# A change to a kernel

A Trainium2 kernel in raw Bass. Each change is traced through the code before it is run; then its result is given, and at the end why.

## The inputs

From the reference program:

~~~python
D_MODEL = 2048
BATCH = 1
SEQ = 256
DEPTH = 1
MLA_HEADS = 8
MLA_NOPE = 128
MLA_ROPE = 64
MLA_V = 128
KV_RANK = 512
ROPE_THETA = 10000.0
MLA_WIDTH = MLA_HEADS * MLA_V
DIFF_HEADS = 8
DIFF_QK = 64
DIFF_V = 2 * DIFF_QK
DIFF_WIDTH = DIFF_HEADS * DIFF_V
Q_BLOCK = 128
EPS = 1e-6
NEG_INF = -1e30
SPLITS = (
    MLA_HEADS * (MLA_NOPE + MLA_ROPE),
    KV_RANK,
    MLA_ROPE,
    DIFF_HEADS * 2 * DIFF_QK,
    DIFF_HEADS * 2 * DIFF_QK,
    DIFF_WIDTH,
    MLA_WIDTH,
    DIFF_WIDTH,
    D_MODEL,
    D_MODEL,
)
IN_WIDTH = sum(SPLITS)
kernel_name = "hybrid_mla_diffattn_gated_block"
_drawn_inputs = setup_inputs
def setup_inputs(seed: int = 0) -> dict:
    key = jax.random.key(seed)
    ks = jax.random.split(key, 20)
    f32 = jnp.float32
    def w(k, shape, fan_in, mult=1.0):
        return jax.random.normal(k, shape, f32) * (mult * fan_in ** -0.5)
    def gain(k, shape):
        return 1.0 + 0.02 * jax.random.normal(k, shape, f32)
    x = jax.random.normal(ks[0], (BATCH, SEQ, D_MODEL), f32)
    c = jax.random.normal(ks[1], (BATCH, D_MODEL), f32)
    positions = jnp.broadcast_to(jnp.arange(SEQ, dtype=jnp.int32)[None, :], (BATCH, SEQ))
    return {
        "x": x,
        "c": c,
        "positions": positions,
        "w_ada": w(ks[2], (DEPTH, D_MODEL, 3 * D_MODEL), D_MODEL, 0.2),
        "b_ada": 0.01 * jax.random.normal(ks[3], (DEPTH, 3 * D_MODEL), f32),
        "g_pre": gain(ks[4], (DEPTH, D_MODEL)),
        "w_in": w(ks[5], (DEPTH, D_MODEL, IN_WIDTH), D_MODEL),
        "g_kv": gain(ks[6], (DEPTH, KV_RANK)),
        "w_ukv": w(ks[7], (DEPTH, KV_RANK, MLA_HEADS * (MLA_NOPE + MLA_V)), KV_RANK),
        "lambda_q1": 0.1 * jax.random.normal(ks[8], (DEPTH, DIFF_QK), f32),
        "lambda_k1": 0.1 * jax.random.normal(ks[9], (DEPTH, DIFF_QK), f32),
        "lambda_q2": 0.1 * jax.random.normal(ks[10], (DEPTH, DIFF_QK), f32),
        "lambda_k2": 0.1 * jax.random.normal(ks[11], (DEPTH, DIFF_QK), f32),
        "g_subln": gain(ks[12], (DEPTH, DIFF_V)),
        "w_o_mla": w(ks[13], (DEPTH, MLA_WIDTH, D_MODEL), MLA_WIDTH),
        "w_o_diff": w(ks[14], (DEPTH, DIFF_WIDTH, D_MODEL), DIFF_WIDTH),
        "w_out": w(ks[15], (DEPTH, D_MODEL, D_MODEL), D_MODEL),
        "g_post": gain(ks[16], (DEPTH, D_MODEL)),
    }
def setup_inputs(seed=0):
    import zlib
    import numpy as np
    out = dict(_drawn_inputs(seed))
    spreads = {}
    factors = {'b_ada': 4.638,
     'g_pre': 8.0,
     'g_kv': 8.0,
     'lambda_q1': 3.606,
     'lambda_k1': 193.784,
     'lambda_q2': 200.0,
     'g_subln': 143.095,
     'g_post': 80.458,
     'lambda_k2': 3.066}
    for name, (base, spread) in spreads.items():
        noise = np.random.default_rng([zlib.crc32(name.encode()), seed]).standard_normal(out[name].shape)
        drawn = base * np.exp(spread * noise) if base else spread * noise
        out[name] = __import__('jax').numpy.asarray(drawn.astype(out[name].dtype))
    for name, factor in factors.items():
        out[name] = (out[name] * factor).astype(out[name].dtype)
    return out
~~~

## The kernel

This version passes the check below. Parts that the changes do not touch are left out, as marked.

~~~python
from contextlib import ExitStack
import math
import concourse.bass as bass
from concourse import mybir
F32 = mybir.dt.float32
F32R = mybir.dt.float32r
BF16 = mybir.dt.bfloat16
I32 = mybir.dt.int32
ALU = mybir.AluOpType
ACT = mybir.ActivationFunctionType
AX_X = mybir.AxisListType.X
P = 128
D = 2048
SEQ = 256
TOK = SEQ // P
KT = D // P
CH = 512
HEADS = 8
NOPE = 128
ROPE = 64
HALF = ROPE // 2
QH = NOPE + ROPE
RANK = 512
# ... lines 24 to 26 left out
MLA_SCALE = (NOPE + ROPE) ** -0.5
DIFF_SCALE = DQK ** -0.5
LAMBDA_INIT = 0.8 - 0.6 * math.exp(-0.3 * 0)
SLOPES = [2.0 ** (-8.0 * (h + 1) / HEADS) for h in range(HEADS)]
ROPE_FREQ = [10000.0 ** (-i / HALF) for i in range(HALF)]
RING = 4
PIECE = 1024
KEYS = P + SEQ
C_Q, C_CKV, C_KR = 0, 1536, 2048
C_QD, C_KD, C_VD, C_GM, C_GD, C_MM, C_MD = 2112, 3136, 4160, 5184, 6208, 7232, 9280
V_SHIFT, V_SCALE, V_GPRE, V_C, V_GKV, V_GSUB = 0, 16, 32, 48, 64, 68
NVEC = 69
# ... lines 39 to 43 left out
def make_jobs():
# ... lines 45 to 48 left out
    for n in range(4):
        jobs += [("mm", n), ("wom", n)]
    for n in range(4):
# ... lines 52 to 66 stand in the diff
OUT_PARTS = [(t, part) for t in range(TOK) for part in (slice(0, D // 4), slice(D // 4, D // 2), slice(D // 2, D))]
LAST_GROUP = 3
PIECES_OF = {"kr": 1, "ukv": 2, "wom": 4, "wod": 4}
def hybrid_block(nc, x, c, positions, w_ada, b_ada, g_pre, w_in, g_kv, w_ukv,
                 lambda_q1, lambda_k1, lambda_q2, lambda_k2, g_subln,
                 w_o_mla, w_o_diff, w_out, g_post, out):
    pieces = []
# ... lines 74 to 93 stand in the diff
        done = EARLY_PAIRS.get((kind, n), 0)
        m = PIECES_OF.get(kind, KT // 2) - done
# ... lines 96 to 117 left out
    with ExitStack() as ctx:
        KB = 1024
        at = [16512]
        def room(size):
            at[0] += size
            return at[0] - size
        def sb(name, shape, dt, offset=None):
            size = 4 if dt != BF16 else 2
            for s in shape[1:]:
                size *= s
# ... lines 128 to 133 stand in the diff
        r_h_hi, r_h_lo, r_o_hi, r_o_lo = room(16 * KB), room(16 * KB), room(16 * KB), room(16 * KB)
        r_a, r_b, r_c = room(32 * KB), room(24 * KB), room(16 * KB)
        h_hi = sb("h_hi", [P, KT, SEQ], F32R, r_h_hi)
        h_lo = sb("h_lo", [P, KT, SEQ], F32R, r_h_lo)
        yg = sb("yg", [P, TOK, D], F32, r_h_hi)
# ... lines 139 to 145 stand in the diff
        rot_a = sb("rot_a", [P, HEADS, HALF], F32, r_o_hi + 6 * KB)
        rot_b = sb("rot_b", [P, HEADS, HALF], F32, r_o_hi + 7 * KB)
# ... lines 148 to 153 left out
        v_mla = sb("v_mla", [P, TOK, HEADS, NOPE], F32, r_a + 20 * KB)
        krT_half = sb("krT_half", [P, 2, SEQ], F32, r_a + 30 * KB)
# ... lines 156 to 168 stand in the diff
        kdT = sb("kdT", [P, HEADS, SEQ], F32, r_b + 8 * KB)
        v_diff = sb("v_diff", [P, TOK, HEADS * P], F32, r_b + 16 * KB)
        ada_ring = sb("ada_ring", [P, RING, 2, 2, 2 * P], F32, r_c)
# ... lines 172 to 175 left out
        stage = sb("stage", [P, TOK, CH], F32)
        tmp = sb("tmp", [P, CH], F32)
        ada_acc = sb("ada_acc", [P, 2, CH], F32)
        r_p = room(2 * 2 * KEYS * 4 + KEYS * 4 + TOK * P * 4)
        probs = sb("probs", [P, 2, 2, KEYS], F32, r_p)
# ... lines 181 to 192 stand in the diff
        cos = sb("cos", [P, TOK, HALF], F32)
        sin = sb("sin", [P, TOK, HALF], F32)
        pos_q = sb("pos_q", [P, TOK], I32)
        pos_qf = sb("pos_qf", [P, TOK], F32)
        mod_gain = sb("mod_gain", [P, KT], F32)
        mod_shift = sb("mod_shift", [P, KT], F32)
        gain_tmp = sb("gain_tmp", [P, 2], F32)
        NR = 3 + HEADS
        R_X, R_CKV, R_HEAD, R_Y = 0, 1, 2, 2 + HEADS
        sumsq = sb("sumsq", [P, NR, TOK], F32)
        variance = sb("variance", [P, NR, TOK], F32)
        rstd = sb("rstd", [P, NR, TOK], F32)
# ... lines 205 to 211 left out
        lam_dot = sb("lam_dot", [P, 2], F32)
        lam_exp = sb("lam_exp", [P, 2], F32)
        lam = sb("lam", [P, 1], F32)
        assert at[0] <= 229368, at[0]
        ps = ctx.enter_context(nc.psum_tensor("ps", [P, 8, CH], F32))
        def sem(name):
            return ctx.enter_context(nc.semaphore(name))
        raw_in = [sem(f"raw_in{i}") for i in range(RING)]
        ada_in = [sem(f"ada_in{i}") for i in range(RING)]
# ... lines 221 to 235 stand in the diff
        lam_dots, lam_exps = sem("lam_dots"), sem("lam_exps")
# ... lines 237 to 253 left out
        y_sums, root_ready = sem("y_sums"), sem("root_ready")
# ... lines 255 to 261 stand in the diff
        dve_step, pool_step = sem("dve_step"), sem("pool_step")
# ... lines 263 to 267 left out
        def wait_acc_read(eng, a):
            if a in by_dve:
                eng.wait_ge(acc_read_dve, by_dve.index(a) + 1)
            elif pieces[start[a]][1] == "wout":
                eng.wait_ge(yg_ready, TOK * (pieces[start[a]][2] + 1))
# ... lines 273 to 276 left out
        mla_at = [(MLA0 + 4 * h, MLA0 + 4 * h + 3, MLA0 + 4 * h + 5, MLA0 + 4 * h + 7) for h in range(HEADS)]
        diff_at = [(DIFF0 + 5 * h, DIFF0 + 5 * h + 6, DIFF0 + 5 * h + 8, DIFF0 + 5 * h + 11) for h in range(HEADS)]
        G_QN, G_CKV, G_QR, G_KR, G_KN, G_D = 0, 4, 6, 8, 9, 13
# ... lines 280 to 298 stand in the diff
        gate_sum_at = [gate_end[n] + (n > 0) for n in range(4)]
        @block.sync
# ... lines 301 to 317 stand in the diff
                                 w_ada[0, 2 * q * P:2 * (q + 1) * P, col:col + 2 * P]
                                 .rearrange("(t p) n -> p t n", p=P)).then_inc(ada_in[n % RING], 16)
            def load_gate(n, i):
                k = n * (KT // 2) + i
                if k >= 2:
                    sp.wait_ge(gate_used, k - 1)
                    sp.wait_ge(gate_used_pool, k - 1)
                else:
                    sp.wait_ge(pv_done, HEADS)
# ... lines 327 to 330 left out
            def load_bias_gain(n):
# ... lines 332 to 337 left out
                sp.dma_start(bias_gain[:, 1, :], g_post[0, n * CH:(n + 1) * CH]
                             .partition_broadcast(P)).then_inc(bias_in, 16)
            for q in range(KT // 2):
                load_ada(0, q)
            for p, (a, kind, n, i, first, last) in enumerate(pieces):
                for j, q in ada_before.get(p, ()):
                    load_ada(j, q)
                if p >= RING:
                    sp.wait_ge(lo_done, p - RING + 1)
# ... lines 347 to 358 stand in the diff
                        load_bias_gain(k // (KT // 2))
                if kind == "wout" and n == 0 and i == 0:
                    sp.wait_ge(piece_used, last_piece("md", 3) + 1)
                    for t in range(TOK):
                        sp.dma_start(x_again[:, t, :], x[0, t * P:(t + 1) * P, :]).then_inc(x_again_in, 16)
            for k, (t, part) in enumerate(OUT_PARTS):
                sp.wait_ge(out_ready, k + 1)
                sp.dma_start(out[0, t * P:(t + 1) * P, part], yg[:, t, part]).then_inc(out_done, 16)
            sp.wait_ge(out_done, 16 * len(OUT_PARTS))
        @block.gpsimd
        def _(pool):
# ... lines 370 to 401 left out
            def add_odd_rows(ring, cc, fresh, used, count):
                if fresh:
                    nc.gpsimd.tensor_scalar(ada_acc[:, 1, :], ring, cc, None, ALU.mult).then_inc(used, 1)
                else:
                    products[0] += 1
                    nc.gpsimd.tensor_scalar(ring, ring, cc, None, ALU.mult).then_inc(odd_products, 1)
# ... lines 408 to 421 stand in the diff
                pool.wait_ge(head_sq, h + 1)
                nc.gpsimd.tensor_scalar(in_range[:, :], sumsq[:, k, :], SQ_LIMIT, SQ_SCALE, ALU.is_lt, ALU.mult)
                nc.gpsimd.tensor_scalar(variance[:, k, :], sumsq[:, k, :], 1.0 / P, EPS * SQ_SCALE ** 2,
                                        ALU.mult, ALU.add).then_inc(var_ready, 1)
# ... lines 426 to 428 left out
                nc.gpsimd.tensor_tensor(rstd[:, k, :], variance[:, k, :], in_range[:, :], ALU.mult).then_inc(rstd_ready, 1)
                pool.wait_ge(rstd_ready, k + 1)
# ... lines 431 to 436 stand in the diff
                             i == 0, gate_used_pool, k + 1)
            work = [(place, 0, lambda k=parts[0]: odd_gate_rows(k)) for place, parts in gate_parts_at.items()]
# ... lines 439 to 483 left out
        def copy_kr(eng):
            eng.wait_ge(kr_turned, 1)
            act.copy(kr_tok[:, :, :], ps[:, 7, 0:TOK * ROPE].rearrange("p (t n) -> p t n", t=TOK)).then_inc(kr_ready, 1)
        def act_silu(n):
            def run(eng):
# ... lines 489 to 495 stand in the diff
                               ACT.Silu).then_inc(silu_ready, 1)
# ... lines 497 to 500 left out
        def act_early(v):
            def run(eng):
                eng.wait_ge(piece_used, visit_end[v] + 1)
# ... lines 504 to 535 left out
        def act_ckv_hi(eng):
# ... lines 537 to 544 left out
            act.copy(ckv_signal[:, 0:1], cols[:, 0:1]).then_inc(tr_copied, 2)
# ... lines 546 to 551 stand in the diff
                        eng.wait_ge(pT_made, m - 1)
                    for b, (lo, hi) in enumerate(((0, P), (P, KEYS))):
                        ins = act.activation(probs[:, m % 2, 0, lo:hi], ps[:, 4, lo:hi], ACT.Exp,
                                             bias=neg_max[:, m % 2, b:b + 1], scale=MLA_SCALE,
                                             accum_out=sums[:, m % 2, b:b + 1])
                else:
                    for b, (lo, hi) in enumerate(((0, P), (P, KEYS))):
                        for w in range(2):
                            s = 2 * b + w
                            ins = act.activation(probs[:, m % 2, w, lo:hi], probs[:, m % 2, w, lo:hi], ACT.Exp,
                                                 bias=neg_max[:, m % 2, s:s + 1], scale=DIFF_SCALE,
                                                 accum_out=sums[:, m % 2, s:s + 1])
# ... lines 564 to 572 left out
        def act_o_hi(m):
            def run(eng):
                eng.wait_ge(oT_made, m + 1)
                scale = 1.0 if m < HEADS else cols[:, NVEC:NVEC + 1]
# ... lines 577 to 603 left out
        for v, visit in enumerate(VISITS):
# ... lines 605 to 612 left out
        for k, (kind, n) in enumerate((("qd", 0), ("qd", 1), ("kd", 0), ("kd", 1))):
# ... lines 614 to 628 left out
        for k, (kind, n) in enumerate((("qd", 0), ("qd", 1), ("kd", 0), ("kd", 1))):
# ... lines 630 to 660 left out
        for n in range(4):
# ... lines 662 to 699 stand in the diff
            steps[0] += 1
            ins.then_inc(dve_step, 1)
            eng.wait_ge(dve_step, steps[0])
# ... lines 703 to 715 left out
        def q_rope(t):
            def run(eng):
# ... lines 718 to 720 left out
                src = q_tok[:, t, :].rearrange("p (h d) -> p h d", d=QH)[:, :, NOPE:QH]
# ... lines 722 to 884 left out
        def dve_m_lo(n):
            def run(eng):
                eng.wait_ge(m_hi_ready, n + 1)
                dve.tensor_tensor(m_lo[:, 4 * n:4 * n + 4, :].rearrange("p (b k) s -> p b (k s)", b=2), ps[:, 4:6, :],
# ... lines 889 to 901 stand in the diff
                n, i = k // (KT // 2), k % (KT // 2)
# ... lines 903 to 909 stand in the diff
            def run(eng):
                eng.wait_ge(gate_used, (n + 1) * (KT // 2))
                eng.wait_ge(gate_used_pool, (n + 1) * (KT // 2))
                dve.tensor_tensor(ada_acc[:, 0, :], ada_acc[:, 0, :], ada_acc[:, 1, :], ALU.add).then_inc(gate_joined, 1)
# ... lines 914 to 942 left out
        for v, visit in enumerate(VISITS):
# ... lines 944 to 970 left out
        for p, parts in gate_parts_at.items():
            for k in parts:
# ... lines 973 to 997 stand in the diff
                dve.tensor_tensor(mod_shift[:, k:k + 2], ps[:, 6, 0:2], cols[:, V_SHIFT + k:V_SHIFT + k + 2], ALU.add)
                link(eng, dve.scalar_tensor_tensor(out=gain_tmp[:, 0:2], in0=ps[:, 6, 2:4], scalar=1.0,
                                                   in1=cols[:, V_SCALE + k:V_SCALE + k + 2],
# ... lines 1001 to 1022 stand in the diff
                for t in range(TOK):
                    link(eng, dve.tensor_scalar(ang[:, t * HALF:(t + 1) * HALF], freq[:, :], pos_qf[:, t:t + 1], None,
                                                ALU.mult))
                def turns(dst, src, turn):
                    link(eng, dve.tensor_scalar(dst, src, 1.0 / turn, ROUND_MAGIC, ALU.mult, ALU.add))
                    link(eng, dve.tensor_scalar(dst, dst, ROUND_MAGIC, None, ALU.subtract))
                def less(dst, k, part, src):
                    link(eng, dve.scalar_tensor_tensor(out=dst, in0=k, scalar=-part, in1=src, op0=ALU.mult, op1=ALU.add))
                turns(k_, ang, BIG_TURN)
                less(ang, k_, BIG_PARTS[0], ang)
                less(ang, k_, BIG_PARTS[1], ang)
                link(eng, dve.tensor_scalar(r_, k_, -BIG_PARTS[2], None, ALU.mult))
                link(eng, dve.tensor_tensor(s_, ang, r_, ALU.add))
                turns(k_, s_, 2.0 * math.pi)
                less(ang, k_, TURN_PARTS[0], ang)
                less(ang, k_, TURN_PARTS[1], ang)
                link(eng, dve.tensor_tensor(ang, ang, r_, ALU.add))
                less(ang, k_, TURN_PARTS[2], ang)
                link(eng, dve.tensor_scalar(s_, ang, 3.1415925, -3.1415925, ALU.min, ALU.max))
                link(eng, dve.tensor_scalar(c_, s_, -1.0, None, ALU.mult))
                link(eng, dve.tensor_tensor(c_, c_, s_, ALU.max))
                link(eng, dve.tensor_scalar(c_, c_, -1.0, math.pi / 2, ALU.mult, ALU.add))
                dve.memset(gain_tmp[:, 0:1], 0.0).then_inc(angles_ready, 1)
                eng.wait_ge(lam_ld, 64)
                link(eng, dve.tensor_tensor(lam_prod[:, 0, :], lam_in[:, 0, :], lam_in[:, 1, :], ALU.mult))
                link(eng, dve.tensor_tensor(lam_prod[:, 1, :], lam_in[:, 2, :], lam_in[:, 3, :], ALU.mult))
# ... lines 1049 to 1054 stand in the diff
                    link(eng, dve.tensor_scalar(d_, tmp[:, 0:n], pos_qf[:, t:t + 1], None, ALU.subtract))
                    link(eng, dve.tensor_scalar(n_, d_, -1.0, None, ALU.mult))
# ... lines 1057 to 1086 stand in the diff
                eng.wait_ge(yg_ready, 3 * TOK + t + 1)
                eng.wait_ge(y_root, t + 1)
                for tile, part in OUT_PARTS:
                    if tile == t:
                        dve.scalar_tensor_tensor(out=yg[:, t, part], in0=yg[:, t, part], scalar=rstd[:, R_Y, t:t + 1],
                                                 in1=x_again[:, t, part], op0=ALU.mult,
                                                 op1=ALU.add).then_inc(out_ready, 1)
        @block.tensor
# ... lines 1095 to 1115 stand in the diff
                bank = group_bank(g)
                if g == G_QN:
                    pe.wait_ge(acc_read_act, 3)
                    pe.wait_ge(early_read, len(VISITS))
                if g == G_QN + 3:
                    pe.wait_ge(kr_ready, 1)
                if g == G_QR:
                    pe.wait_ge(lo_done, PH1 + 6 + 1)
# ... lines 1124 to 1243 left out
                pe_after[gate_sum_at[n]].append(lambda n=n: gate_sum(n))
# ... lines 1245 to 1273 stand in the diff
                if kind == "wom" and n == 0 and first:
# ... lines 1275 to 1346 left out
~~~

## The check

Each version is built for the chip and then run in the instruction-level simulator with its race detector on. The run must end, and the outputs must be finite and agree with the reference within bounds. A version can fail by a data race, a semaphore race, a deadlock, NaN or inf, wrong values, a read of memory that it has not written, or a refusal by the build. The simulator fills memory that was never written with NaN and refuses most reads of bytes that still belong to an earlier tile.

## Change 1, to the kernel above

~~~diff
--- before.py
+++ after.py
@@ -52,15 +52,17 @@
         jobs += [("md", n), ("wod", n)]
     jobs += [("wout", n) for n in range(4)]
     return jobs
-VISITS = [
-    (1, ("vd", 0), (0, 1)), (1, ("vd", 1), (0, 1)),
-    (2, ("gate", 3), (0, 1, 2)), (2, ("gate", 1), (0, 1, 2)),
-    (3, ("gate", 2), (0, 1, 2, 3)), (3, ("ckv", 0), (0, 1, 2, 3)),
-    (4, ("gate", 0), (0, 1, 2, 3, 4)), (4, ("vd", 0), (2, 3, 4)),
-    (5, ("vd", 1), (2, 3, 4, 5)), (5, ("gate", 3), (3, 4, 5)),
-    (6, ("gate", 1), (3, 4, 5, 6)), (6, ("gate", 2), (4, 5, 6)),
-    (7, ("ckv", 0), (4, 5, 6, 7)), (7, ("gate", 0), (5, 6, 7)),
+PERIODS = [
+    [0, (("vd", 0), (0,)), 1, (("vd", 1), (0,)), 2, (("gate", 0), (0,))],
+    [0, (("gate", 1), (0, 1)), 1, (("gate", 2), (0, 1)), 2],
+    [(("gate", 3), (0, 1, 2)), 0, (("vd", 0), (1, 2)), 1, 2],
+    [(("ckv", 0), (0, 1, 2, 3)), 0, (("vd", 1), (1, 2, 3)), 1, 2],
+    [(("gate", 0), (1, 2, 3, 4)), 0, (("gate", 1), (2, 3, 4)), 1, 2],
+    [(("gate", 2), (2, 3, 4, 5)), 0, (("gate", 3), (3, 4, 5)), 1, 2],
+    [(("vd", 0), (3, 4, 5, 6)), 0, (("vd", 1), (4, 5, 6)), 1, 2],
+    [(("ckv", 0), (4, 5, 6, 7)), 0, (("gate", 0), (5, 6, 7)), 1, 2],
 ]
+VISITS = [(j, *step) for j, period in enumerate(PERIODS) for step in period if not isinstance(step, int)]
 EARLY_PAIRS = {}
 for _, job, pairs in VISITS:
     EARLY_PAIRS[job] = EARLY_PAIRS.get(job, 0) + len(pairs)
@@ -74,20 +76,20 @@
     start, end = {}, {}
     visit_end = []
     first_part = []
-    for j in range(KT // 2):
+    for j, period in enumerate(PERIODS):
         first_part.append([])
-        here = [v for v, visit in enumerate(VISITS) if visit[0] == j]
-        for ch in range(3):
-            if ch < len(here):
-                pairs = VISITS[here[ch]][2]
+        for step in period:
+            if isinstance(step, int):
+                first_part[j].append(len(pieces))
+                start.setdefault(step, len(pieces))
+                end[step] = len(pieces)
+                pieces.append((step, "q", step, j, j == 0, j == KT // 2 - 1))
+            else:
+                pairs = step[1]
                 for i in pairs:
                     first_part[j].append(len(pieces))
-                    pieces.append((None, "early", here[ch], i, i == pairs[0], i == pairs[-1]))
+                    pieces.append((None, "early", len(visit_end), i, i == pairs[0], i == pairs[-1]))
                 visit_end.append(len(pieces) - 1)
-            first_part[j].append(len(pieces))
-            start.setdefault(ch, len(pieces))
-            end[ch] = len(pieces)
-            pieces.append((ch, "q", ch, j, j == 0, j == KT // 2 - 1))
     PH1 = len(pieces)
     acc_of = {("q", i): i for i in range(3)}
     for a, (kind, n) in enumerate(make_jobs(), start=3):
@@ -128,6 +130,10 @@
             if offset is None:
                 offset = room((size + 31) // 32 * 32)
             return nc.alloc_sbuf_tensor_at(name, shape, dt, offset=offset)
+        cols = sb("cols", [P, NVEC + 3], F32)
+        causal = sb("causal", [P, P], F32)
+        half_rows = sb("half_rows", [P, 2], F32)
+        room(17 * KB - at[0])
         w_raw = sb("w_raw", [P, RING, PIECE], F32)
         w_hi = sb("w_hi", [P, RING, PIECE], F32R)
         w_lo = sb("w_lo", [P, RING, PIECE], F32R)
@@ -139,7 +145,7 @@
         x_again = sb("x_again", [P, TOK, D], F32, r_h_lo)
         o_hi = sb("o_hi", [P, KT, SEQ], F32R, r_o_hi)
         o_lo = sb("o_lo", [P, KT, SEQ], F32R, r_o_lo)
-        xnT = sb("xnT", [P, KT, SEQ], F32, r_o_hi)
+        xT = sb("xT", [P, KT, SEQ], F32, r_o_hi)
         x_tok = sb("x_tok", [P, TOK, D], F32, r_o_lo)
         kr_tok = sb("kr_tok", [P, TOK, ROPE], F32, r_o_hi + 4 * KB)
         kr_dup = sb("kr_dup", [P, TOK, 2 * ROPE], F32, r_o_hi + 5 * KB)
@@ -156,13 +162,15 @@
         merged = sb("merged", [P, TOK, D], F32, r_a)
         post_gain = sb("post_gain", [P, D], F32, r_a + 16 * KB)
         ckv_part = sb("ckv_part", [P, TOK, CH], F32, r_a + 24 * KB)
-        x_diag = sb("x_diag", [P, TOK, P], F32, r_a + KB)
+        root_diag = sb("root_diag", [P, TOK, P], F32, r_a + KB)
+        root_row = sb("root_row", [P, SEQ], F32, r_a + 2 * KB)
+        sq_junk = sb("sq_junk", [P, D], F32, r_a + 8 * KB)
+        ada_acc2 = sb("ada_acc2", [P, 2, CH], F32, r_a + 4 * KB)
         kr_raw = sb("kr_raw", [P, SEQ], F32, r_a + 29 * KB)
         gate_ring = sb("gate_ring", [P, 2, PIECE], F32, r_a + 24 * KB)
         q_tok = sb("q_tok", [P, TOK, HEADS * QH], F32, r_b)
         qr_tok = sb("qr_tok", [P, TOK, HEADS, ROPE], F32, r_b + 12 * KB)
         lam_in = sb("lam_in", [P, 4, DQK], F32, r_b + 20 * KB)
-        pos_row = sb("pos_row", [P, SEQ], I32, r_b + 21 * KB)
         angle = sb("angle", [P, 5, TOK * HALF], F32, r_b + 22 * KB)
         lam_prod = sb("lam_prod", [P, 2, DQK], F32, r_b + 23 * KB + 256)
         qdT = sb("qdT", [P, HEADS, SEQ], F32, r_b)
@@ -181,12 +189,11 @@
         probsT = sb("probsT", [P, KEYS], F32, r_p + 4 * KEYS * 4)
         o_gated = sb("o_gated", [P, TOK, P], F32, r_p + 5 * KEYS * 4)
         vd_part = sb("vd_part", [P, 2, TOK, CH], F32, r_p)
-        dist = sb("dist", [P, KEYS], F32)
+        r_dist = room(KEYS * 4)
+        dist = sb("dist", [P, KEYS], F32, r_dist)
+        pos_row = sb("pos_row", [P, SEQ], I32, r_dist + P * 4)
         vec_rows = sb("vec_rows", [P, P], F32, r_a)
-        cols = sb("cols", [P, NVEC + 3], F32)
         ident = sb("ident", [P, P], F32)
-        half_rows = sb("half_rows", [P, 2], F32)
-        causal = sb("causal", [P, P], F32)
         causal_far = sb("causal_far", [P, P], F32)
         ones = sb("ones", [P, P], F32)
         freq = sb("freq", [P, HALF], F32)
@@ -221,15 +228,16 @@
         gate_in = [sem(f"gate_in{i}") for i in range(2)]
         hi_done, lo_done, piece_used = sem("hi_done"), sem("lo_done"), sem("piece_used")
         x_in = [sem(f"x_in{t}") for t in range(TOK)]
-        vec_in, pos_in, lam_ld = sem("vec_in"), sem("pos_in"), sem("lam_ld")
+        vec_in, pos_in, pos_row_in, lam_ld = sem("vec_in"), sem("pos_in"), sem("pos_row_in"), sem("lam_ld")
         consts = sem("consts")
         cols_T, cols_ready = sem("cols_T"), sem("cols_ready")
-        x_sq, rstd_ready, xn_ready = sem("x_sq"), sem("rstd_ready"), sem("xn_ready")
+        x_sq, rstd_ready, diag_ready = sem("x_sq"), sem("rstd_ready"), sem("diag_ready")
+        root_spread, root_row_ready = sem("root_spread"), sem("root_row_ready")
         var_ready = sem("var_ready")
         xT_made, xT_copied = sem("xT_made"), sem("xT_copied")
         ada_used, ada_acc_ready, ada_summed, mod_ready = (
             sem("ada_used"), sem("ada_acc_ready"), sem("ada_summed"), sem("mod_ready"))
-        h_hi_ready, h_lo_ready = sem("h_hi_ready"), sem("h_lo_ready")
+        h_full_ready, h_hi_ready, h_lo_ready = sem("h_full_ready"), sem("h_hi_ready"), sem("h_lo_ready")
         acc_read_act, acc_read_dve = sem("acc_read_act"), sem("acc_read_dve")
         tr_made, tr_copied = sem("tr_made"), sem("tr_copied")
         angles_ready, cossin_ready = sem("angles_ready"), sem("cossin_ready")
@@ -255,7 +263,7 @@
         silu_ready = sem("silu_ready")
         early_read = sem("early_read")
         kr_turned, kr_ready = sem("kr_turned"), sem("kr_ready")
-        ada_used_pool, gate_used_pool = sem("ada_used_pool"), sem("gate_used_pool")
+        gate_used_pool = sem("gate_used_pool")
         gate_joined = sem("gate_joined")
         ada_odd = sem("ada_odd")
         odd_products = sem("odd_products")
@@ -280,19 +288,21 @@
         N_GROUPS = G_D + 8
         def group_bank(g):
             return 4 + g % 4 if g < G_KN else 5
-        POOL_FROM = 3
-        pool_parts = lambda j: max(0, j + 1 - POOL_FROM) * (KT // 2)
         ada_before = {}
         for j in range(KT // 2 - 1):
             own = first_part[j]
             for q in range(KT // 2):
                 ada_before.setdefault(own[1 + q * (len(own) - 1) // (KT // 2)], []).append((j + 1, q))
-        mod_after = {first_part[j][0]: j for j in range(KT // 2)}
-        h_after = {}
-        for j in range(KT // 2):
-            reads_h = min(k for k, p in enumerate(first_part[j])
-                          if pieces[p][1] == "q" or pieces[p][3] == j)
-            h_after[first_part[j][max(0, reads_h - 2)]] = j
+        sum_before = {first_part[j][-1]: j + 1 for j in range(KT // 2 - 1)}
+        sums_until = lambda p: 1 + sum(place <= p for place in sum_before)
+        mod_after = {first_part[j][0]: j for j in range(2, KT // 2)}
+        mod_after |= {0: 0, first_part[0][-1]: 1}
+        h_hi_after = {p + 1: j for p, j in mod_after.items() if j >= 2} | {2: 0, first_part[0][-1]: 1}
+        h_lo_after = {p + (j >= 2): j for p, j in mod_after.items()}
+        first_use = {}
+        for p in range(PH1):
+            first_use.setdefault(pieces[p][3], p)
+        acc_of_group = lambda j: ada_acc if j % 2 == 0 else ada_acc2
         GATE0, GATE_STEP = first_piece("mm", 0) + 5, 3
         gate_parts_at = {GATE0 + GATE_STEP * k: (k,) for k in range(4 * (KT // 2))}
         gate_end = [GATE0 + GATE_STEP * (8 * n + 7) for n in range(4)]
@@ -301,17 +311,10 @@
         def _(sp):
             for t in range(TOK):
                 sp.dma_start(x_tok[:, t, :], x[0, t * P:(t + 1) * P, :]).then_inc(x_in[t], 16)
-            sp.dma_start(vec_rows[V_C:V_C + KT, :], c[0, :].rearrange("(r n) -> r n", n=P)).then_inc(vec_in, 16)
-            for row, n, v in ((V_SHIFT, KT, b_ada[0, 0:D]), (V_SCALE, KT, b_ada[0, D:2 * D]),
-                              (V_GPRE, KT, g_pre[0, :]), (V_GKV, RANK // P, g_kv[0, :]),
-                              (V_GSUB, 1, g_subln[0, :])):
-                sp.dma_start(vec_rows[row:row + n, :], v.rearrange("(r n) -> r n", n=P)).then_inc(vec_in, 16)
             def load_ada(j, q):
                 n = j * (KT // 2) + q
                 if n >= RING:
                     sp.wait_ge(ada_used, n - RING + 1)
-                    if n - RING >= POOL_FROM * (KT // 2):
-                        sp.wait_ge(ada_used_pool, n - RING + 1 - POOL_FROM * (KT // 2))
                 for s in range(2):
                     col = s * D + j * 2 * P
                     sp.dma_start(ada_ring[:, n % RING, :, s, :],
@@ -347,12 +350,8 @@
                 dst = w_raw[:, p % RING, :]
                 dst = dst.rearrange("p (t n) -> p t n", n=ROPE if kind == "kr" else CH)
                 sp.dma_start(dst, piece_source(kind, n, i)).then_inc(raw_in[p % RING], 16)
-                if p == 0:
-                    sp.dma_start(pos_row[:, :], positions[0, :].partition_broadcast(P)).then_inc(pos_in, 16)
-                    with nc.allow_non_contiguous_dma(reason="256 positions, once"):
-                        sp.dma_start(pos_q[:, :], positions[0, :].rearrange("(t p) -> p t", p=P)).then_inc(pos_in, 16)
-                    for k, v in enumerate((lambda_q1, lambda_k1, lambda_q2, lambda_k2)):
-                        sp.dma_start(lam_in[:, k, :], v[0, :].partition_broadcast(P)).then_inc(lam_ld, 16)
+                if p == 8:
+                    sp.dma_start(pos_row[:, :], positions[0, :].partition_broadcast(P)).then_inc(pos_row_in, 16)
                 for k in gate_parts_at.get(p + 1, ()):
                     load_gate(k // (KT // 2), k % (KT // 2))
                     if k % (KT // 2) == 4:
@@ -408,14 +407,6 @@
                     pool.wait_ge(odd_products, products[0])
                     pool.wait_ge(used, count - 1)
                     nc.gpsimd.tensor_tensor(ada_acc[:, 1, :], ada_acc[:, 1, :], ring, ALU.add).then_inc(used, 1)
-            pool.wait_ge(cols_ready, 1)
-            for n in range(POOL_FROM * (KT // 2), (KT // 2) ** 2):
-                j, q = n // (KT // 2), n % (KT // 2)
-                if q == 0 and j >= 1:
-                    pool.wait_ge(ada_summed, j)
-                pool.wait_ge(ada_in[n % RING], 32 * (n // RING + 1))
-                add_odd_rows(ada_ring[:, n % RING, 1, :, :].rearrange("p s n -> p (s n)"),
-                             cols[:, V_C + 2 * q + 1:V_C + 2 * q + 2], q == 0, ada_used_pool, n + 1 - POOL_FROM * (KT // 2))
             inverse_root(R_CKV, ckv_sq, 1, RANK)
             def head_root(h):
                 k = R_HEAD + h
@@ -431,6 +422,8 @@
             def odd_gate_rows(k):
                 n, i = k // (KT // 2), k % (KT // 2)
                 pool.wait_ge(gate_in[k % 2], 16 * (k // 2 + 1))
+                if k == 0:
+                    pool.wait_ge(ada_summed, KT // 2)
                 if i == 0 and n >= 1:
                     pool.wait_ge(gate_summed, n)
                 add_odd_rows(gate_ring[:, k % 2, CH:2 * CH], cols[:, V_C + 2 * i + 1:V_C + 2 * i + 2],
@@ -489,7 +482,6 @@
                 if n == 0:
                     eng.wait_ge(early_read, len(VISITS))
                     eng.wait_ge(ada_used, (KT // 2) ** 2)
-                    eng.wait_ge(ada_used_pool, pool_parts(KT // 2 - 1))
                 else:
                     eng.wait_ge(acc_read_dve, dve_reads("gate", n))
                 act.activation(silu_gate[:, n // 2, :, n % 2 * CH:(n % 2 + 1) * CH], gate_part_sum[:, n, :, :],
@@ -546,6 +538,9 @@
         ckv_signal = sb("ckv_signal", [P, 1], F32)
         def act_exps(m):
             def run(eng):
+                if m == 0:
+                    eng.wait_ge(lam_dots, 1)
+                    act.activation(lam_exp[:, :], lam_dot[:, :], ACT.Exp).then_inc(lam_exps, 1)
                 eng.wait_ge(max_ready, m + 1)
                 if m < HEADS:
                     if m >= 2:
@@ -662,38 +657,49 @@
             act_after[merge_at[n] + 4].append(act_m_hi(n))
         @block.scalar
         def _(eng):
-            eng.wait_ge(x_in[0], 16)
-            act.activation(xnT[:, 0:KT // 2, :].rearrange("p k s -> p (k s)"), x_tok[:, 0, :], ACT.Square,
-                           accum_out=sumsq[:, R_X, 0:1]).then_inc(x_sq, 1)
-            eng.wait_ge(x_sq, TOK)
-            eng.wait_ge(cols_T, 1)
-            act.copy(cols[:, 0:NVEC], ps[:, 7, 0:NVEC]).then_inc(cols_ready, 1)
+            with nc.allow_non_contiguous_dma(reason="256 positions, once"):
+                eng.dma_start(pos_q[:, :], positions[0, :].rearrange("(t p) -> p t", p=P)).then_inc(pos_in, 16)
+            eng.dma_start(vec_rows[V_C:V_C + KT, :], c[0, :].rearrange("(r n) -> r n", n=P)).then_inc(vec_in, 16)
+            for row, n, v in ((V_SHIFT, KT, b_ada[0, 0:D]), (V_SCALE, KT, b_ada[0, D:2 * D]),
+                              (V_GPRE, KT, g_pre[0, :]), (V_GKV, RANK // P, g_kv[0, :]),
+                              (V_GSUB, 1, g_subln[0, :])):
+                eng.dma_start(vec_rows[row:row + n, :], v.rearrange("(r n) -> r n", n=P)).then_inc(vec_in, 16)
+            for k, v in enumerate((lambda_q1, lambda_k1, lambda_q2, lambda_k2)):
+                eng.dma_start(lam_in[:, k, :], v[0, :].partition_broadcast(P)).then_inc(lam_ld, 16)
+            for t in range(TOK):
+                eng.wait_ge(x_in[t], 16)
+                if t:
+                    eng.wait_ge(x_sq, t)
+                act.activation(sq_junk[:, :], x_tok[:, t, :], ACT.Square, accum_out=sumsq[:, R_X, t:t + 1]).then_inc(x_sq, 1)
+                if t == 0:
+                    eng.wait_ge(cols_T, 1)
+                    act.copy(cols[:, 0:NVEC], ps[:, 7, 0:NVEC]).then_inc(cols_ready, 1)
             for g in range(KT // 2):
                 eng.wait_ge(xT_made, g + 1)
-                act.copy(xnT[:, 2 * g:2 * g + 2, :], ps[:, 6 + g % 2, :]).then_inc(xT_copied, 1)
+                t, k = g // 4, g % 4 * 4
+                act.copy(xT[:, k:k + 4, t * P:(t + 1) * P],
+                         ps[:, g % 6, :].rearrange("p (k n) -> p k n", k=4)).then_inc(xT_copied, 1)
+            eng.wait_ge(root_spread, 1)
+            act.copy(root_row[:, :], ps[:, 7, 0:SEQ]).then_inc(root_row_ready, 1)
+            eng.wait_ge(angles_ready, 1)
+            act.activation(sin[:, :, :].rearrange("p t i -> p (t i)"), angle[:, 3, :], ACT.Sin)
+            act.activation(cos[:, :, :].rearrange("p t i -> p (t i)"), angle[:, 4, :], ACT.Sin).then_inc(cossin_ready, 1)
             def make_h_hi(j):
-                eng.wait_ge(mod_ready, j + 1)
+                eng.wait_ge(h_full_ready, j + 1)
                 for b in range(2):
                     k = 2 * j + b
-                    ins = act.activation(h_hi[:, k, :], xnT[:, k, :], ACT.Identity,
-                                         bias=mod_shift[:, k:k + 1], scale=mod_gain[:, k:k + 1])
+                    ins = act.activation(h_hi[:, k, :], stage[:, 0, b * SEQ:(b + 1) * SEQ], ACT.Identity,
+                                         bias=mod_shift[:, k:k + 1])
                 ins.then_inc(h_hi_ready, 1)
-            eng.wait_ge(xT_copied, KT // 2)
             for p, (a, kind, n, i, first, last) in enumerate(pieces):
                 eng.wait_ge(raw_in[p % RING], 16 * (p // RING + 1))
                 if p >= RING:
                     eng.wait_ge(piece_used, p - RING + 1)
                 act.copy(w_hi[:, p % RING, :], w_raw[:, p % RING, :]).then_inc(hi_done, 1)
-                if p == first_part[3][5]:
-                    eng.wait_ge(angles_ready, 1)
-                    act.activation(sin[:, :, :].rearrange("p t i -> p (t i)"), angle[:, 3, :], ACT.Sin)
-                    act.activation(cos[:, :, :].rearrange("p t i -> p (t i)"), angle[:, 4, :], ACT.Sin).then_inc(cossin_ready, 1)
-                    eng.wait_ge(lam_dots, 1)
-                    act.activation(lam_exp[:, :], lam_dot[:, :], ACT.Exp).then_inc(lam_exps, 1)
                 for work in act_after[p]:
                     work(eng)
-                if p in h_after:
-                    make_h_hi(h_after[p])
+                if p in h_hi_after:
+                    make_h_hi(h_hi_after[p])
         dve = nc.vector
         steps = [0]
         def link(eng, ins):
@@ -889,13 +895,12 @@
                                   m_hi[:, 4 * n:4 * n + 4, :].rearrange("p (b k) s -> p b (k s)", b=2).bitcast(F32),
                                   ALU.subtract).then_inc(m_lo_ready, 1)
             return run
-        def add_rows(eng, src, cc, t, fresh, last, signal):
+        def add_rows(eng, acc, src, cc, fresh, last, signal):
             if fresh:
-                ins = dve.tensor_scalar(ada_acc[:, t, :], src, cc, None, ALU.mult)
+                ins = dve.tensor_scalar(acc, src, cc, None, ALU.mult)
             else:
                 eng.wait_ge(*last)
-                ins = dve.scalar_tensor_tensor(out=ada_acc[:, t, :], in0=src, scalar=cc, in1=ada_acc[:, t, :],
-                                               op0=ALU.mult, op1=ALU.add)
+                ins = dve.scalar_tensor_tensor(out=acc, in0=src, scalar=cc, in1=acc, op0=ALU.mult, op1=ALU.add)
             ins.then_inc(signal, 1)
         def gate_part(k):
             def run(eng):
@@ -903,7 +908,9 @@
                 eng.wait_ge(gate_in[k % 2], 16 * (k // 2 + 1))
                 if i == 0 and n >= 1:
                     eng.wait_ge(gate_summed, n)
-                add_rows(eng, gate_ring[:, k % 2, 0:CH], cols[:, V_C + 2 * i:V_C + 2 * i + 1], 0, i == 0,
+                if k == 0:
+                    eng.wait_ge(ada_summed, KT // 2)
+                add_rows(eng, ada_acc[:, 0, :], gate_ring[:, k % 2, 0:CH], cols[:, V_C + 2 * i:V_C + 2 * i + 1], i == 0,
                          (gate_used, k), gate_used)
             return run
         def join_gate(n):
@@ -973,25 +980,16 @@
                 dve_after[p].append(gate_part(k))
         @block.vector
         def _(eng):
-            eng.wait_ge(x_in[1], 16)
-            dve.scalar_tensor_tensor(out=xnT[:, KT // 2:KT, :].rearrange("p k s -> p (k s)"), in0=x_tok[:, 1, :],
-                                     scalar=1.0, in1=x_tok[:, 1, :], op0=ALU.mult, op1=ALU.mult,
-                                     accum_out=sumsq[:, R_X, 1:2]).then_inc(x_sq, 1)
-            eng.wait_ge(cols_ready, 1)
-            link(eng, dve.tensor_scalar(cols[:, NVEC:NVEC + 1], cols[:, V_GSUB:V_GSUB + 1], 1.0 - LAMBDA_INIT, None,
-                                        ALU.mult))
             def ada_part(j, q):
                 n = j * (KT // 2) + q
-                if q == 0 and j >= 1:
-                    eng.wait_ge(ada_summed, j)
+                if q == 0 and j >= 2:
+                    eng.wait_ge(ada_summed, j - 1)
                 eng.wait_ge(ada_in[n % RING], 32 * (n // RING + 1))
-                rows = [ada_ring[:, n % RING, t, :, :].rearrange("p s n -> p (s n)") for t in range(2)]
-                cc = [cols[:, V_C + 2 * q + t:V_C + 2 * q + t + 1] for t in range(2)]
-                if j < POOL_FROM:
-                    add_rows(eng, rows[1], cc[1], 1, q == 0, (ada_odd, n), ada_odd)
-                    add_rows(eng, rows[0], cc[0], 0, q == 0, (ada_used, n), ada_used)
-                else:
-                    add_rows(eng, rows[0], cc[0], 0, q == 0, (ada_used, n), ada_used)
+                acc = acc_of_group(j)
+                for t, done in ((1, ada_odd), (0, ada_used)):
+                    row = ada_ring[:, n % RING, t, :, :].rearrange("p s n -> p (s n)")
+                    cc = cols[:, V_C + 2 * q + t:V_C + 2 * q + t + 1]
+                    add_rows(eng, acc[:, t, :], row, cc, q == 0, (done, n), done)
             def modulation(j):
                 eng.wait_ge(ada_summed, j + 1)
                 k = 2 * j
@@ -1001,22 +999,28 @@
                                                    op0=ALU.add, op1=ALU.add))
                 dve.tensor_tensor(mod_gain[:, k:k + 2], gain_tmp[:, 0:2], cols[:, V_GPRE + k:V_GPRE + k + 2],
                                   ALU.mult).then_inc(mod_ready, 1)
-            def make_h_lo(j):
+            def make_h(j):
                 eng.wait_ge(mod_ready, j + 1)
-                eng.wait_ge(xT_copied, KT // 2)
-                if j >= 1:
+                if j == 0:
+                    eng.wait_ge(root_row_ready, 1)
+                else:
                     eng.wait_ge(h_lo_ready, j)
                 for b in range(2):
                     k = 2 * j + b
-                    ins = dve.tensor_scalar(stage[:, 0, b * SEQ:(b + 1) * SEQ], xnT[:, k, :], mod_gain[:, k:k + 1],
-                                            mod_shift[:, k:k + 1], ALU.mult, ALU.add)
-                link(eng, ins)
+                    ins = dve.scalar_tensor_tensor(out=stage[:, 0, b * SEQ:(b + 1) * SEQ], in0=xT[:, k, :],
+                                                   scalar=mod_gain[:, k:k + 1], in1=root_row[:, :], op0=ALU.mult,
+                                                   op1=ALU.mult)
+                ins.then_inc(h_full_ready, 1)
+            def make_h_lo(j):
                 eng.wait_ge(h_hi_ready, j + 1)
-                dve.tensor_tensor(h_lo[:, 2 * j:2 * j + 2, :].rearrange("p k s -> p (k s)"), stage[:, 0, :],
-                                  h_hi[:, 2 * j:2 * j + 2, :].rearrange("p k s -> p (k s)").bitcast(F32),
-                                  ALU.subtract).then_inc(h_lo_ready, 1)
+                for b in range(2):
+                    k = 2 * j + b
+                    ins = dve.scalar_tensor_tensor(out=h_lo[:, k, :], in0=stage[:, 0, b * SEQ:(b + 1) * SEQ],
+                                                   scalar=mod_shift[:, k:k + 1], in1=h_hi[:, k, :].bitcast(F32),
+                                                   op0=ALU.add, op1=ALU.subtract)
+                ins.then_inc(h_lo_ready, 1)
             def angles():
-                eng.wait_ge(pos_in, 32)
+                eng.wait_ge(pos_in, 16)
                 eng.wait_ge(consts, 3)
                 link(eng, dve.tensor_copy(pos_qf[:, :], pos_q[:, :]))
                 ang, k_, r_, s_, c_ = (angle[:, i, :] for i in range(5))
@@ -1049,6 +1053,7 @@
                 dve.tensor_reduce(lam_dot[:, :], lam_prod[:, :, :], AX_X, ALU.add).then_inc(lam_dots, 1)
             def distances():
                 eng.wait_ge(consts, 6)
+                eng.wait_ge(pos_row_in, 16)
                 link(eng, dve.tensor_copy(tmp[:, 0:SEQ], pos_row[:, :]))
                 for lo, t, n in ((0, 0, P), (P, 1, SEQ)):
                     d_, n_ = dist[:, lo:lo + n], tmp[:, SEQ:SEQ + n]
@@ -1057,30 +1062,38 @@
                     link(eng, dve.tensor_tensor(d_, d_, n_, ALU.max))
                 for lo in (0, SEQ):
                     link(eng, dve.tensor_tensor(dist[:, lo:lo + P], dist[:, lo:lo + P], causal_far[:, :], ALU.add))
+            def mix_weight():
                 eng.wait_ge(lam_exps, 1)
                 link(eng, dve.scalar_tensor_tensor(out=lam[:, :], in0=lam_exp[:, 0:1], scalar=LAMBDA_INIT,
                                                    in1=lam_exp[:, 1:2], op0=ALU.add, op1=ALU.subtract))
-            eng.wait_ge(rstd_ready, 1)
-            for t in range(TOK):
-                dve.tensor_scalar(x_diag[:, t, :], ident[:, :], rstd[:, R_X, t:t + 1], None, ALU.mult).then_inc(xn_ready, 1)
+            angles()
+            eng.wait_ge(cols_ready, 1)
+            link(eng, dve.tensor_scalar(cols[:, NVEC:NVEC + 1], cols[:, V_GSUB:V_GSUB + 1], 1.0 - LAMBDA_INIT, None,
+                                        ALU.mult))
             for q in range(KT // 2):
                 ada_part(0, q)
+                if q == 2:
+                    eng.wait_ge(rstd_ready, 1)
+                    for t in range(TOK):
+                        ins = dve.tensor_scalar(root_diag[:, t, :], ident[:, :], rstd[:, R_X, t:t + 1], None, ALU.mult)
+                    ins.then_inc(diag_ready, 1)
             for p, (a, kind, n, i, first, last) in enumerate(pieces):
                 for j, q in ada_before.get(p, ()):
                     ada_part(j, q)
                 eng.wait_ge(hi_done, p + 1)
                 dve.tensor_tensor(w_lo[:, p % RING, :], w_raw[:, p % RING, :],
                                   w_hi[:, p % RING, :].bitcast(F32), ALU.subtract).then_inc(lo_done, 1)
-                if p == first_part[3][1]:
-                    angles()
-                if p == first_part[4][1]:
+                if p == mla_at[1][0]:
                     distances()
+                if p == mla_at[3][0]:
+                    mix_weight()
                 for work in dve_after[p]:
                     work(eng)
                 if p in mod_after:
                     modulation(mod_after[p])
-                if p in h_after:
-                    make_h_lo(h_after[p])
+                    make_h(mod_after[p])
+                if p in h_lo_after:
+                    make_h_lo(h_lo_after[p])
             eng.wait_ge(x_again_in, 16 * TOK)
             for t in range(TOK):
                 y_gain(3, [t])(eng)
@@ -1095,21 +1108,17 @@
         def _(pe):
             mm = nc.tensor.matmul
             tr = nc.tensor.transpose
-            sum_before = {first_part[j][-1]: j + 1 for j in range(KT // 2 - 1)}
             def ada_sum(j):
                 pe.wait_ge(ada_used, (j + 1) * (KT // 2))
-                if pool_parts(j):
-                    pe.wait_ge(ada_used_pool, pool_parts(j))
-                if j == 0:
-                    pe.wait_ge(xT_copied, KT // 2)
-                else:
+                if j:
                     pe.wait_ge(mod_ready, j)
-                visits = sum(visit[0] < j for visit in VISITS)
-                if visits:
-                    pe.wait_ge(early_read, visits)
+                    visits = sum(end < place for end in visit_end for place, k in sum_before.items() if k == j)
+                    if visits:
+                        pe.wait_ge(early_read, visits)
+                acc = acc_of_group(j)
                 for b in range(4):
                     for t in range(2):
-                        ins = mm(ps[:, 6, b:b + 1], lhsT=ada_acc[:, t, b * P:(b + 1) * P], rhs=ones[:, 0:1],
+                        ins = mm(ps[:, 6, b:b + 1], lhsT=acc[:, t, b * P:(b + 1) * P], rhs=ones[:, 0:1],
                                  start=t == 0, stop=t == 1)
                 ins.then_inc(ada_summed, 1)
             def group(g):
@@ -1245,29 +1254,33 @@
             pe.wait_ge(consts, 2)
             pe.wait_ge(vec_in, 16 * 6)
             tr(ps[:, 7, 0:NVEC], vec_rows[0:NVEC, :], ident[0:NVEC, 0:NVEC]).then_inc(cols_T, 1)
-            pe.wait_ge(xn_ready, TOK)
             for g in range(KT // 2):
-                if g == 1:
-                    pe.wait_ge(cols_ready, 1)
-                if g >= 2:
-                    pe.wait_ge(xT_copied, g - 1)
-                for b in range(2):
-                    for t in range(TOK):
-                        k = 2 * g + b
-                        ins = mm(ps[:, 6 + g % 2, b * SEQ + t * P:b * SEQ + (t + 1) * P],
-                                 lhsT=x_tok[:, t, k * P:(k + 1) * P], rhs=x_diag[:, t, :], start=True, stop=True)
+                t, k = g // 4, g % 4 * 4
+                if g % 4 == 0:
+                    pe.wait_ge(x_in[t], 16)
+                if g >= 6:
+                    pe.wait_ge(xT_copied, g - 5)
+                for b in range(4):
+                    ins = tr(ps[:, g % 6, b * P:(b + 1) * P], x_tok[:, t, (k + b) * P:(k + b + 1) * P], ident[:, :])
                 ins.then_inc(xT_made, 1)
+            pe.wait_ge(diag_ready, 1)
+            pe.wait_ge(cols_ready, 1)
+            for t in range(TOK):
+                ins = mm(ps[:, 7, t * P:(t + 1) * P], lhsT=ones[:, :], rhs=root_diag[:, t, :], start=True, stop=True)
+            ins.then_inc(root_spread, 1)
             ada_sum(0)
             for p, (a, kind, n, i, first, last) in enumerate(pieces[:NP - LAST_GROUP]):
                 if p in sum_before:
                     ada_sum(sum_before[p])
-                if kind == "q" and n == 0:
-                    pe.wait_ge(h_lo_ready, i + 1)
-                if kind == "early":
+                if p == 0:
+                    pe.wait_ge(xT_copied, KT // 2)
+                if p < PH1 and p == first_use[i]:
                     pe.wait_ge(h_lo_ready, i + 1)
                 if kind == "early" and first:
-                    pe.wait_ge(mod_ready, VISITS[n][0] + 1)
-                    if n:
+                    pe.wait_ge(mod_ready, sums_until(p))
+                    if n == 0:
+                        pe.wait_ge(root_row_ready, 1)
+                    else:
                         pe.wait_ge(early_read, n)
                 if kind == "ukv" and n == 0 and first:
                     pe.wait_ge(ckv_lo, 2)
~~~

### Trace

1. The hunks, in order.
- `VISITS` becomes `PERIODS` (17 visits instead of 14), and piece order follows it.
- `cols`, `causal` and `half_rows` move to the front, with a pad to 17 KiB.
- `xnT` becomes `xT` (raw x transposed). `root_diag`, `root_row`, `sq_junk` and `ada_acc2` go over `r_a`. `pos_row` goes over `dist`.
- New semaphores are `pos_row_in`, `diag_ready`, `root_spread`, `root_row_ready` and `h_full_ready`. `ada_used_pool` goes.
- New tables are `sum_before`, `mod_after`, `h_hi_after`, `h_lo_after` and `first_use`.
- SP loses the small loads to ACT. Pool loses its ada share.
- ACT does both squares, the `xT` copies and an early Sin. `lam_exp` moves into `act_exps(0)`.
- DVE takes all ada rows and splits h into `make_h` and `make_h_lo`. Distances and lambda move late.
- PE transposes x in banks 0-5, spreads the root in bank 7 and sums ada in bank 6.

2. Piece counts. Periods hold 6, 7, 8, 10, 10, 10, 10, 10 pieces, so `PH1` = 71. The old list gave 24 + 47 = 71. Early totals become vd0 7, vd1 7, gate0 8, gate1 5, gate2 6, gate3 6, ckv 8. The remaining pieces are 1+1+3+2+2 = 9, as before (3+2+1+1+2). Each job's pairs are contiguous from 0, so `done` still names the next pair. The later schedule keeps its length.

3. Space. `cols` 288, `causal` 512 and `half_rows` 32 give 16512 + 832 = 17344, and the pad is 64 to 17408. Net growth is 64 bytes, because the three were removed further down and `pos_row` sits inside `dist` (512 + 1024 = 1536). The total cannot be formed with lines 205 to 211 missing.

4. Overlays in `r_a`: `vec_rows` 0-512 B, `root_diag` 1-2 KiB, `root_row` 2-3, `ada_acc2` 4-8, `sq_junk` 8-16. These are disjoint. Tensors on lines 148 to 153 are not printed; no printed phase-1 writer hits these ranges.

5. Startup. ACT issues six `vec_in` loads (96, and PE waits `16 * 6`), one `pos_in` (DVE waits 16) and four `lam_ld` (64). All precede ACT's first wait, so `angles()` at DVE's start cannot starve. Both squares write `sq_junk`, and the second waits `x_sq` 1.

6. PE banks. Transpose groups 0-5 use banks 0-5. Group 6 reuses bank 0 after `xT_copied` 1, and group 7 reuses bank 1 after 2. Bank 7 holds the vector transpose until `cols_ready`, which the root matmul waits for. The two `start=True` root matmuls write disjoint columns; the Trainium skill says that flag clears written-bits and not data, and nothing accumulates afterwards. Piece 0 waits `xT_copied` 8, and visit 0 waits `root_row_ready`. Bank 6 is untouched before `ada_sum(0)`.

7. Is the root oriented correctly? All-ones `lhsT` times a diagonal puts rstd of token n in every partition at column n. `xT` has tokens on the free axis, so `xT * mod_gain * root_row + mod_shift` is the modulated norm. ACT adds the shift when rounding, and `make_h_lo` adds it again before subtracting `h_hi`. The algebra agrees.

8. Ada buffers. Group 0 uses `ada_acc` and group 1 `ada_acc2` fresh. Group 2 waits `ada_summed` 1 and group 7 waits 6. Row 1 waits `ada_odd` n and row 0 `ada_used` n, so each accumulation waits for its predecessor. Gate parts reuse `ada_acc`; DVE and Pool both wait `ada_summed` 8 at k = 0. Pool's removed `cols_ready` wait is covered there, since `ada_used` only rises after DVE waited for `cols_ready`. SP's ring wait on `ada_used` suffices because DVE issues row 1 before row 0 on its in-order queue.

9. `stage`. `make_h(j)` waits `h_lo_ready` j, whose producer waited `h_hi_ready` j. Both readers of the old contents are therefore done. Other users of `stage` at p and p+1 are on unprinted lines.

10. Order of the h stages. For j = 0, DVE runs modulation, `make_h(0)` and `make_h_lo(0)` at p = 0, while ACT's `make_h_hi(0)` comes at p = 2. ACT's copies of pieces 0-2 need no used piece. For j = 1 everything is at p = 5, and PE sums before piece 5. For j = 2, modulation is at 13, h hi/lo at 14, and first use is piece 15. Later first uses are 24, 34, 44, 54, 64 against h at 22, 32, 42, 52, 62. Each is ready ahead of its use.

11. Can visits lock against this? At p = 5 `ada_sum(1)` waits `early_read` 2 (visits ending at 1 and 3). At p = 12 `ada_sum(2)` waits 5 (the last ends at 11). DVE blocks in `modulation(1)` at 5 and `modulation(2)` at 13, so a DVE early reader must sit at most two pieces after its end.
On ACT, `act_after[2]` runs before `make_h_hi(0)`. Were `act_early(0)` placed there, its wait for `piece_used` 2 would block the h that piece 0 needs. Placed at 3 it is safe, and visit 1 at 5 still precedes `make_h_hi(1)`. An offset of two satisfies both. Lines 605 to 612 and 914 onward, which set the placement, are left out, so this is an open risk and not a finding.

12. Three visits per job. vd0, vd1 and gate0 now have three visits where all jobs had two. The first-or-add handling is left out, so no fault can be read from it.

13. Visit waits in banks 6 and 7. `sums_until(1)` = 1, `sums_until(5)` = 2, `sums_until(13)` = 3. Modulation for each comes after DVE's `lo_done` of that same piece, so PE gets both.

14. Late work. `pos_row` loads at p = 8; `distances` waits `pos_row_in` and copies it into `tmp` through a `link` before overwriting `dist`. `mix_weight` at `mla_at[3][0]` waits `lam_exps` from `act_exps(0)`, whose own wait `lam_dots` was met at startup. `lam_in`, `angle` and `lam_prod` are consumed before the loop. `act_silu` now needs only `ada_used` 64, which covers every ring reader because Pool no longer touches that ring.

15. Weighing. No printed line fails. The riskiest new access is `stage` held from `make_h` to `make_h_lo`, closed by `h_lo_ready` and `h_hi_ready`. The main doubt is a deadlock from early-reader placement (step 11), then the three-visit sums. The forecast is a pass.

Verdict before the run: it passes the check (chance of passing: 66 in 100).

### Result

The version passed the check. It also gave the right result on a Trainium2 chip.

## Why change 1 passed

A near version failed with a data race:

~~~text
RaceCondition: Single-core race (core 0)
READ(mod_gain_115) without proper synchronization with prior op WRITE(mod_gain_115) which is DVE instruction #46, but this READ is only synchronized with DVE instructions through #45.
Prior Instruction I-2478 : DVE TensorTensor wait:S[dve_step]>=23 out=[dt.float32@mod_gain_115_set:[[16, 128], [1, 2]]] in=[dt.float32@gain_tmp_117_set:[[2, 128], [1, 2]], dt.float32@cols_49_set+32:[[72, 128], [1, 2]]] op=AluOpType.mult  update:S[mod_ready]++1
[cut]
~~~

From that version to this one:

~~~diff
--- before.py
+++ after.py
@@ -1001,4 +1001,5 @@
                                   ALU.mult).then_inc(mod_ready, 1)
             def make_h(j):
+                eng.wait_ge(mod_ready, j + 1)
                 if j == 0:
                     eng.wait_ge(root_row_ready, 1)
@@ -1062,4 +1063,5 @@
                 for lo in (0, SEQ):
                     link(eng, dve.tensor_tensor(dist[:, lo:lo + P], dist[:, lo:lo + P], causal_far[:, :], ALU.add))
+            def mix_weight():
                 eng.wait_ge(lam_exps, 1)
                 link(eng, dve.scalar_tensor_tensor(out=lam[:, :], in0=lam_exp[:, 0:1], scalar=LAMBDA_INIT,
@@ -1084,4 +1086,6 @@
                 if p == mla_at[1][0]:
                     distances()
+                if p == mla_at[3][0]:
+                    mix_weight()
                 for work in dve_after[p]:
                     work(eng)
~~~

The place most easily broken is a same-engine read-after-write on DVE. `modulation(j)` ends by writing `mod_gain[:, k:k + 2]` with `.then_inc(mod_ready, 1)`. `make_h(j)` follows on the same queue and takes `scalar=mod_gain[:, k:k + 1]`. The line that orders them is `eng.wait_ge(mod_ready, j + 1)` at the top of `make_h`.

The near version lacked that line. For j = 0 its only other wait is `root_row_ready`, which ACT raises and which says nothing of the DVE write. The message fits j = 0: I-2478, DVE instruction #46, waits `dve_step` >= 23, reads `cols_49_set+32`, which is `V_GPRE` with k = 0, and raises `mod_ready`. The read was ordered only through #45, likely the `link` before it. The message's cut hides the reader; it is likely the `scalar_tensor_tensor` in `make_h`.

The rule comes from the message and from the Trainium skill's Vector engine page, which reports a `[P,1]` operand from the preceding op read stale when no semaphore stands between. The kernel before the change had the same wait in `make_h_lo`; the split had to carry it over to the new first reader. The near version on a chip: not run.

The trace in hindsight. The forecast was right. Steps 8 to 10 and 14 carried it, by following the ada, `stage`, h and late-work waits. No step tests the `mod_gain` write against its read in `make_h`, the edge on which the near version failed; step 15 names `stage` as the riskiest access instead.

Two steps are false. Step 1 lists `sum_before` and `mod_after` as new tables, though the kernel before the change had both; the change moves the first and redefines the second. Step 13 says "Modulation for each comes after DVE's lo_done of that same piece"; for visit 0, whose first piece is 1, `modulation(0)` runs at piece 0. The conclusion stands.

Steps 11 and 12 rested on left-out lines. That an offset of two would satisfy both bounds follows from the printed lines, but the offset that the kernel uses is not shown. The pass settles that the unseen early-reader placement does not deadlock and that jobs with three visits sum correctly.

To carry over. When a function is split so that a new DVE instruction becomes the first reader of a per-partition scalar that DVE has just written, check that the wait on the writer's semaphore moved with that read, since the engine's queue order does not cover it.
